# A change to a kernel

A Trainium2 kernel in raw Bass. Each change is traced through the code before it is run; then its result is given, and at the end why.

## The inputs

From the reference program:

~~~python
D_MODEL = 2048
BATCH = 1
SEQ = 256
DEPTH = 2
N_A_LAYERS = DEPTH // 2
N_B_LAYERS = DEPTH - N_A_LAYERS
RMS_EPS = 1e-6
E_A = D_MODEL
POOL_WINDOWS = (2, 4, 8, 16)
N_POOL_GROUPS = len(POOL_WINDOWS)
POOL_GROUP_DIM = E_A // N_POOL_GROUPS
HEAD_DIM = 128
HEADS_PER_GROUP = D_MODEL // HEAD_DIM
DILATED_PAIRS = ((128, 1), (512, 4), (2048, 16))
N_DIL_GROUPS = len(DILATED_PAIRS)
E_B = HEADS_PER_GROUP * HEAD_DIM
ROPE_THETA = 10000.0
NEG_INF = -1e30
N_A_LAYERS_2 = DEPTH // 2
N_B_LAYERS_2 = DEPTH - N_A_LAYERS_2
GM_WIDTH = 2 * D_MODEL
GM_GROUPS = 16
GM_GROUP_DIM = GM_WIDTH // GM_GROUPS
CHUNK = 128
N_HEADS = 16
QK_NOPE_DIM = 128
QK_ROPE_DIM = 64
V_HEAD_DIM = 128
Q_LORA_RANK = 512
KV_LORA_RANK = 512
ATTN_WIDTH = N_HEADS * V_HEAD_DIM
Q_BLOCK = 128
EPS = 1e-6
_drawn_inputs = setup_inputs
def setup_inputs(seed=0):
    out = dict(first_inputs(seed))
    for name, value in second_inputs(seed + 1).items():
        if name != "x":
            out[name + "_2"] = value
    return out
def setup_inputs(seed=0):
    import zlib
    import numpy as np
    out = dict(_drawn_inputs(seed))
    spreads = {}
    factors = {'norm_kv': 3.822,
     'norm_b': 3.725,
     'ada_b_2': 3.884,
     'norm_g_2': 8.0,
     'a_ln_g_2': 8.0,
     'a_ln_b_2': 8.0,
     'a_b_s_2': 3.958,
     'kv_ada_b_2': 8.0,
     'kv_norm_g_2': 8.0,
     'kv_g_kva_2': 23.758,
     'kv_g_kn_2': 24.285,
     'kv_g_kr_2': 27.996,
     'b_g_qa_2': 8.0,
     'b_g_qn_2': 26.569,
     'b_g_qr_2': 30.241}
    for name, (base, spread) in spreads.items():
        noise = np.random.default_rng([zlib.crc32(name.encode()), seed]).standard_normal(out[name].shape)
        drawn = base * np.exp(spread * noise) if base else spread * noise
        out[name] = __import__('jax').numpy.asarray(drawn.astype(out[name].dtype))
    for name, factor in factors.items():
        out[name] = (out[name] * factor).astype(out[name].dtype)
    return out
~~~

## The kernel

This version passes the check below. Parts that the changes do not touch are left out, as marked.

~~~python
from contextlib import ExitStack
import concourse.bass as bass
from concourse import mybir
ALU = mybir.AluOpType
ACT = mybir.ActivationFunctionType
AX_X = mybir.AxisListType.X
F32 = mybir.dt.float32
F32R = mybir.dt.float32r
P = 128
D = 2048
S = 256
NT = S // P
NB = 512
KC = D // P
CPU = 4
# ... lines 16 to 24 left out
PRODUCTS = [
# ... lines 26 to 30 left out
TURNS = [("xa", 8), ("pool", 8), ("ya", 8), ("xb", 8), ("k", 8), ("q", 32), ("xg", 8),
         ("yg", 16), ("xq", 8), ("ckv", 2), ("kr", 1), ("cq", 2), ("kn", 8), ("uq", 24)]
SMALLS = [("in_b", 80), ("xg", 1), ("gate0", 1), ("in_uz", 16), ("gate1", 1), ("uq", 48)]
def starts(table):
    at, out = 0, {}
# ... lines 36 to 39 left out
BLOCK0 = starts([(name, n) for name, n, _, _ in PRODUCTS])
UNIT0 = starts([(name, n * u) for name, n, _, u in PRODUCTS])
UNITS = sum(n * u for _, n, _, u in PRODUCTS)
TURN0, SMALL0 = starts(TURNS), starts(SMALLS)
HALF = CPU // 2 * NB
# ... lines 45 to 54 left out
HI0 = starts([("xa", 8), ("pool", 8), ("ya", 8), ("xb", 16), ("o", 8), ("xg", 8), ("yg", 16),
              ("ckv", 2), ("cq", 2), ("o2", 8)])
HEAD_STEPS = {2: [("scores", 0)], 4: [("turn", 0), ("scores", 1)], 5: [("weigh", 0)],
# ... lines 58 to 62 left out
        for part in head_steps.get(q, ()):
# ... lines 64 to 75 left out
LATENT_USES = {part: k for k, part in enumerate(part for q in range(6) for part in LATENT_STEPS[q])}
def read_out(b0):
    return 2 * (b0 // 2) + 4
def turn_read(g):
    return g // 2 + 2
def small_read(k):
    return k // 2 + 2
# ... lines 83 to 91 stand in the diff
VEC0 = starts(VECTORS)
NVEC = sum(n for _, n in VECTORS)
MOD0 = starts([("shift0", 16), ("scale0", 16), ("gate0", 16), ("kvshift", 16), ("kvscale", 16),
               ("shift1", 16), ("scale1", 16), ("gate1", 16)])
TAB0 = starts([("ident", 128), ("ones", 128), ("tri", 128), ("cos", 128), ("sin", 256), ("eps", 1)])
# ... lines 97 to 99 left out
        self.eng, self.sem, self.base, self.n = eng, sem, 0, 0
    def did(self, ins):
        ins.then_inc(self.sem, 1)
        self.n += 1
    def wait(self):
        self.eng.wait_ge(self.sem, self.base + self.n)
class Loop:
    def __init__(self, eng, times, chain=None, steps=0):
        self.eng, self.times, self.chain, self.steps = eng, times, chain, steps
    def __enter__(self):
        self.ctx = self.eng.Fori(0, self.times)
        j = self.ctx.__enter__()
        if self.chain is not None:
            self.before = self.chain.n
            self.chain.base = self.before + self.steps * j if self.steps else self.before
            self.chain.n = 0
        return j
    def __exit__(self, *exc):
        if self.chain is not None and exc[0] is None:
            assert self.chain.n == self.steps, f"the loop makes {self.chain.n} steps, not {self.steps}"
            self.chain.base, self.chain.n = 0, self.before + self.times * self.steps
        return self.ctx.__exit__(*exc)
# ... lines 122 to 125 left out
def build(nc, x, units, ada_units, vectors, tables, masks, pools, rope_2, spatial, norm_row, c_row, ln_rows, g_kr, g_qr, out):
    with ExitStack() as ctx:
        def sb(name, shape, dt=F32):
            return ctx.enter_context(nc.sbuf_tensor(name, shape, dt))
        def sem(name):
            return ctx.enter_context(nc.semaphore(name))
        res = sb("res", [P, NT, D])
        side = sb("side", [P, NT, D])
        side_flat = side[:].rearrange("p t n -> p (t n)")
        xa = [sb("xa_hi", [P, KC, S], F32R), sb("xa_lo", [P, KC, S], F32R)]
        xb = [sb("xb_hi", [P, KC, S], F32R), sb("xb_lo", [P, KC, S], F32R)]
        raw = [sb(f"raw{i}", [P, CPU * NB]) for i in range(2)]
# ... lines 138 to 143 left out
        values = wide[:, 16 * S:].rearrange("p (t n) -> p t n", t=NT)
        vmix = wide[:].rearrange("p (t n) -> p t n", t=NT)
# ... lines 146 to 150 left out
        small = sb("small", [P, 768])
# ... lines 152 to 157 left out
        ident, ones, tri = (tab[:, TAB0[n]:TAB0[n] + 128] for n in ("ident", "ones", "tri"))
# ... lines 159 to 162 left out
        mod = sb("mod", [P, 4 * ADA_BLOCKS])
# ... lines 164 to 166 left out
        stat = sb("stat", [P, 88])
# ... lines 168 to 170 left out
        bn = side_flat[:, 2048:2048 + NT * 8 * 6].rearrange("p (t n) -> p t n", t=NT)
        heads_out = side_flat[:, 0:NT * NB].rearrange("p (t n) -> p t n", t=NT)
        weighed = res
        q_t = side_flat[:, NT * NB:].rearrange("p (g s) -> p g s", g=4 * DIL)
        yrows = side_flat[:, 2048:3072].rearrange("p (t n) -> p t n", t=NT)
        ws_raw, ws = side_flat[:, 1024:1280], side_flat[:, 1280:1536]
        qn_t = ada_raw[0][:, 0:4 * S].rearrange("p (h s) -> p h s", h=4)
# ... lines 178 to 183 stand in the diff
            return a[:, start:start + n] if isinstance(start, int) else a[:, bass.ds(start, n)]
        def v(name, c=0, n=1):
            return vec[:, VEC0[name] + c:VEC0[name] + c + n]
        banks = [ctx.enter_context(nc.psum_tensor(f"bank{i}", [P, NB], F32)) for i in range(8)]
        turn_bank, small_bank = banks[4:6], banks[6:8]
# ... lines 189 to 197 left out
        factor_ready, scaled = sem("factor_ready"), sem("scaled")
        inv_ready, xa_ready = sem("inv_ready"), sem("xa_ready")
        raw_in = [sem(f"raw_in{i}") for i in range(2)]
        hi_done, lo_done, half_used = sem("hi_done"), sem("lo_done"), sem("half_used")
        bank_free = [sem(f"bank_free{i}") for i in range(2)]
        turned = sem("turned")
        hi_turned = sem("hi_turned")
        turn_free = [sem(f"turn_free{i}") for i in range(2)]
        small_done = sem("small_done")
# ... lines 207 to 215 left out
        mod_ready = sem("mod_ready")
        scores_ready, exp_ready, probs_ready = sem("scores_ready"), sem("exp_ready"), sem("probs_ready")
# ... lines 218 to 223 stand in the diff
        rows_out, rows_split = sem("rows_out"), sem("rows_split")
        spilled, reloaded = sem("spilled"), sem("reloaded")
# ... lines 226 to 229 left out
        def _(sp):
            def load_x(i):
                a, b = X_PIECES[i]
                sp.dma_start(res[:, :, a:b], x.rearrange("(t p) n -> p t n", p=P)[:, :, a:b]).then_inc(x_in[i], 16)
            load_x(0)
            sp.dma_start(tab[:, 0:P], tables[:, 0:P]).then_inc(ident_in, 16)
            load_x(1)
            def load_unit(n0, step=0, j=0):
                src = units[n0] if isinstance(j, int) else units[bass.ds(n0 + step * j, 1)].rearrange("u p n -> (u p) n")
                if n0 >= 2:
                    sp.wait_ge(lo_done, 2 * (n0 - 2) + 2 + 2 * step * j)
                sp.dma_start(raw[n0 % 2][:], src).then_inc(raw_in[n0 % 2], 16)
            def load_ada(m0, step=0, j=0):
                if m0 >= 2:
                    sp.wait_ge(ada_steps, m0 - 1 + step * j)
                src = ada_units[m0] if isinstance(j, int) else ada_units[bass.ds(m0 + step * j, 1)].rearrange("u p n -> (u p) n")
                sp.dma_start(ada_raw[m0 % 2][:], src).then_inc(ada_in[m0 % 2], 16)
            sp.dma_start(raw[0][:, HALF:], units[0][:, HALF:]).then_inc(raw_in[0], 16)
# ... lines 248 to 250 left out
            sp.dma_start(vec[:, KC:], vectors[:, KC:]).then_inc(vec_in, 16)
            load_x(4)
            sp.dma_start(tab[:, P:], tables[:, P:]).then_inc(tab_in, 16)
# ... lines 254 to 257 left out
            sp.dma_start(pool_tab, pools).then_inc(pool_in, 16)
# ... lines 259 to 272 left out
            n0, m0 = UNIT0["grp"] + 4, 8 * ADA0["out_a"] + 2
            for n in range(4):
                load_unit(n0 + n)
            sp.dma_start(mask[:], masks).then_inc(mask_in, 16)
            with Loop(sp, (UNIT0["in_b"] - UNIT0["out_a"]) // 2) as j:
                for i in range(2):
                    load_unit(UNIT0["out_a"] + 4 + i, 2, j)
                    load_ada(m0 + i, 2, j)
            n0, m0 = UNIT0["in_b"] + 4, 8 * ADA0["in_b"] + 2
            for j, table in enumerate(ADA_STEPS):
                for q in range(SET_UNITS if j < 4 else GATE_UNITS):
                    load_unit(n0)
                    n0 += 1
# ... lines 286 to 292 stand in the diff
            n0, m0 = UNIT0["out_g"] + 4, 8 * ADA0["out_g"] + 2
            sp.dma_start(mask[:, 0:640], rope_2).then_inc(mask_in, 16)
            with Loop(sp, (ADA_UNITS - m0) // 2) as j:
                for i in range(2):
                    load_unit(n0 + i, 2, j)
                    load_ada(m0 + i, 2, j)
            n0 += ADA_UNITS - m0
# ... lines 300 to 302 left out
            while n0 < UNIT0["in_q"]:
                sp.wait_ge(lo_done, 2 * (n0 - 2) + 2)
                dst, src = (a.rearrange("p (i n) -> p i n", i=2)[:, :, 0:CPU // 2 * width(n0)] for a in (raw[n0 % 2][:], units[n0]))
                sp.dma_start(dst, src).then_inc(raw_in[n0 % 2], 16)
# ... lines 307 to 311 left out
            for j in range(3):
                sp.wait_ge(res_ready, 8 + j + 1)
                sp.dma_start(out.rearrange("(t p) n -> p t n", p=P)[:, :, j * NB:(j + 1) * NB],
                             res[:, :, j * NB:(j + 1) * NB]).then_inc(stored, 16)
            for t in range(NT):
                sp.wait_ge(res_ready if t else last_added, 8 + 4 if t else 2)
                sp.dma_start(out[t * P:(t + 1) * P, 3 * NB:], res[:, t, 3 * NB:]).then_inc(stored, 16)
            sp.wait_ge(stored, 5 * 16)
        @block.gpsimd
        def _(pool):
# ... lines 322 to 327 left out
            with Loop(pool, 8) as j:
                pool.wait_ge(turned, TURN0["yg"])
# ... lines 330 to 344 left out
        def _(pe):
            def turn_ahead(g0, src, i, groups=8):
                g = i + 2
                if g < 8:
                    if src is res:
                        pe.wait_ge(x_in[X_PIECE_OF[g]], 16)
                    elif g % 2 == 0:
# ... lines 352 to 360 stand in the diff
                    pe.wait_ge(bank_free[b0 % 2], 2 * (b0 // 2) + 2 + bs * j)
                for n, q in enumerate(qs, n0):
                    slot = n % 2
                    if before is not None:
                        before(q)
# ... lines 366 to 371 stand in the diff
                        if by_chunk and c < 2:
                            if t == 0:
                                pe.wait_ge(lo_done if c else first_lo_done, 1)
                        elif cc % 2 == 0 and t == 0:
                            pe.wait_ge(lo_done, 2 * n + half + 1 + 2 * us * j)
# ... lines 377 to 385 stand in the diff
                            else:
# ... lines 387 to 398 stand in the diff
                        then(n - n0)
            def await_turn_bank(g0, gs=0, j=0):
                pe.wait_ge(turn_free[g0 % 2], g0 // 2 + 1 + gs // 2 * j)
            def turn(g0, pieces, gs=0, j=0, wait=True):
                bank = turn_bank[g0 % 2]
                if wait:
                    await_turn_bank(g0, gs, j)
# ... lines 406 to 408 left out
                last.then_inc(turned, 1)
# ... lines 410 to 412 left out
            def use(k0, ks=0, j=0):
                pe.wait_ge(small_free[k0 % 2], k0 // 2 + 1 + ks // 2 * j)
                return small_bank[k0 % 2]
            def turn_gates(name):
                at = MOD0[name]
                pe.wait_ge(mod_ready, (at + KC) // 4)
                pe.transpose(use(SMALL0[name])[0:KC, 0:P], mod[:, at:at + KC], ident).then_inc(small_done, 1)
            def turn_probs(bank, ready, heads, tile1):
# ... lines 421 to 423 left out
                last.then_inc(small_done, 1)
            def weigh(bank, k_probs, more, at):
# ... lines 426 to 429 left out
                pe.matmul(bank[:, P:2 * P], probs_t[:, 2 * P:3 * P], vals[1], start=False, stop=True)\
                    .then_inc(small_done, 1)
# ... lines 432 to 434 left out
                turn(TURN0["xa"] + g, tiles(res, 2 * P * g))
            def in_a(j, first):
# ... lines 437 to 443 left out
                for i in range(2):
                    g0 = TURN0["pool"] + i
                    bank = turn_bank[g0 % 2]
# ... lines 447 to 471 left out
                turn(TURN0["xb"] + g, tiles(res, 2 * P * g))
# ... lines 473 to 476 left out
            for b in range(4):
                product("out_a", b, xa, first_group=None if b else TURN0["ya"],
                        then=turn_last_gated if b == 0 else lambda q: turn_residual(2 * b - 2 + q) if q < 2 else None)
            def kv(j, first):
                product("kv", 0, xb, bs=2, us=8, j=j, first_group=TURN0["xb"] if first else None,
                        then=turn_last_residual if first else None)
# ... lines 483 to 492 left out
            def scores_1(h, k, j):
                for t, groups in ((0, (0, 1, 2)), (1, (0, 1)), (1, (2,))):
                    bank, n = use(k), (t + 1) * P
# ... lines 496 to 527 left out
            for j in range(4):
                for b in range(3):
                    product("in_b", 3 * j + b, xa, then=lambda q: set_step(j, 4 * b + q),
                            before=None if j or b else await_rows)
            for b in range(4):
                product("in_b", 12 + b, xa, then=lambda q: set_step(4, 4 * b + q))
            def await_heads(q):
                for i in range(2):
                    g = g0 + 24 + 2 * q + i
                    pe.wait_ge(turn_free[g % 2], g // 2 + 2)
            product("out_b", 0, xb, before=await_heads, then=lambda q: turn_heads(3) if q == 1 else None)
            def turn_sum(g):
                b0 = BLOCK0["out_b"] + g // 2
                pe.wait_ge(bank_free[b0 % 2], read_out(b0))
                turn(TURN0["xg"] + g, tiles(res, 2 * P * g))
            for b in range(1, 4):
                product("out_b", b, xb, qs=range(3) if b == 3 else None,
                        then=lambda q: turn_sum(2 * b - 2 + q) if q < 2 else None)
            product("out_b", 3, xb, qs=(3,), n0=15, by_tile=True)
            def turn_by_tile(g0, src, at, ready, values):
                for i in range(2):
                    await_turn_bank(g0 + i)
                for t in range(NT):
                    pe.wait_ge(ready, values[t])
                    for i in range(2):
                        for cc in range(2):
                            cols = src[:, t, at + (2 * i + cc) * P:at + (2 * i + cc + 1) * P]
# ... lines 555 to 572 stand in the diff
                k0 = SMALL0["in_uz"]
                product("in_uz", 0, xa, bs=2, us=8, j=j)
                if before is not None:
                    k = k0 + 1
                    pe.wait_ge(small_free[k % 2], small_read(k) + before)
                    for i in range(2):
                        turn(TURN0["yg"] + i, tiles(yrows, 2 * P * i), 2, before)
                product("in_uz", 1, xa, bs=2, us=8, j=j)
                pe.wait_ge(row_read, 5 + j)
                for t in range(NT):
                    bank = use(k0 + t, 2, j)
# ... lines 584 to 586 left out
                    last.then_inc(small_done, 1)
# ... lines 588 to 600 left out
                        product("out_g", 7, X, qs=(3,), n0=4 * 7 + 3, by_tile=True)
# ... lines 602 to 716 left out
        def _(act):
            steps = Chain(act, act_steps)
            def hi_half(n0, i, us=0, j=0):
                if i == 0:
                    act.wait_ge(raw_in[n0 % 2], 16 * (n0 // 2 + 1) + 8 * us * j)
                if n0 >= 2:
                    act.wait_ge(half_used, 2 * (n0 - 2) + i + 1 + 2 * us * j)
                act.activation(half_of(w_hi, n0, i), half_of(raw, n0, i), ACT.Copy).then_inc(hi_done, 1)
            def split_hi(n0, us=0, j=0):
                if n0 >= UNITS:
                    return
                for i in range(2):
                    hi_half(n0, i, us, j)
# ... lines 730 to 793 left out
            def chunk(X, c):
                return X[0][:, c, :] if isinstance(c, int) else X[0][:, bass.ds(c, 1), :].rearrange("p c s -> p (c s)")
# ... lines 796 to 909 left out
            def take_gate(b):
# ... lines 911 to 913 left out
                par = (GATE_BLOCK0 + b) % 2
# ... lines 915 to 946 left out
            def square_plain(b):
                b0 = BLOCK0["out_b"] + b
                act.wait_ge(bank_free[b0 % 2], read_out(b0))
# ... lines 950 to 953 left out
            def scaled_group(g):
                act.wait_ge(turned, TURN0["xg"] + g + 1)
                bank = turn_bank[(TURN0["xg"] + g) % 2]
                for cc in range(2):
                    c = 2 * g + cc
                    last = act.activation(side_flat[:, c * S:(c + 1) * S], bank[:, cc * S:(cc + 1) * S], ACT.Copy,
                                          scale=mul[:, 0, c:c + 1])
                last.then_inc(turn_free[(TURN0["xg"] + g) % 2], 1)
            for q in range(16):
                if q == 0:
                    act.wait_ge(gated, 4)
                    act.dma_start(res[:], held).then_inc(reloaded, 16)
                elif q == 4:
                    act.wait_ge(gain_ready, 1)
                if q < 15:
                    split_hi(UNIT0["out_b"] + q + 2)
                if q == 1:
                    split_heads(3)
                if q in (4, 8, 12):
                    b = q // 4 - 1
                    for t in range(NT):
                        square_weighted(b, t, block_sums[:, t, b:b + 1])
# ... lines 976 to 981 stand in the diff
                        steps.did(act.activation(block_sums[:, t, 0:3], block_sums[:, t, 0:3], ACT.Copy,
                                                 accum_out=stat[:, t:t + 1]))
# ... lines 984 to 987 left out
            for t in range(NT):
                square_weighted(3, t, stat[:, 68 + t:69 + t])
# ... lines 990 to 1012 stand in the diff
                steps.did(act.activation(plain_sums[:, t, :], plain_sums[:, t, :], ACT.Copy, accum_out=stat[:, 80 + t:81 + t]))
            steps.wait()
            act.activation(stat[:, 82:84], stat[:, 80:82], ACT.Sqrt, scale=1.0 / D, bias=eps).then_inc(rms_ready, 1)
            def modulated(src, g, k, shift, n):
                if n >= 2:
                    act.wait_ge(rows_split, 8 + n - 1)
                for cc in range(2):
                    c = 2 * g + cc
                    last = act.activation(rbuf[:, n % 2, cc * S:(cc + 1) * S], src[:, cc * S:(cc + 1) * S],
                                          ACT.Identity, bias=mod[:, MOD0[shift] + c:MOD0[shift] + c + 1],
                                          scale=mul[:, k, c:c + 1])
                    if n == 0 and cc == 0:
                        last.then_inc(chunk_hi, 1)
                last.then_inc(rows_out, 1)
# ... lines 1027 to 1032 stand in the diff
            peeled(act, 4, in_v, steps)
            def copy_gates(k):
                act.wait_ge(small_done, k + 1)
                act.activation(gate_cols[:], small_bank[k % 2][0:KC, 0:P], ACT.Copy).then_inc(small_free[k % 2], 1)
            copy_gates(SMALL0["gate0"])
# ... lines 1038 to 1040 left out
            def in_uz(j, before):
                par, ps = after("in_uz", 0, us=8, j=j)
                k = SMALL0["in_uz"] + 1
                act.wait_ge(small_free[k % 2], small_read(k) - 1 + j)
                for t in range(NT):
                    act.activation(ubuf[:, t, :], ps[t][:], ACT.Gelu_apprx_tanh).then_inc(bank_free[par], 1)
# ... lines 1047 to 1049 left out
                par, ps = after("in_uz", 1, us=8, j=j)
                for t in range(NT):
                    act.activation(rbuf[:, t, :], ps[t][:], ACT.Silu).then_inc(bank_free[par], 1)
# ... lines 1053 to 1101 left out
            for q in range(4):
                split_hi(n0 + q)
                late_modulated(q)
                if q == 1:
                    act.wait_ge(half_used, 2 * n0)
                    par, ps = BLOCK0["dkv"] % 2, [banks[2 * (BLOCK0["dkv"] % 2) + t] for t in range(NT)]
# ... lines 1108 to 1260 left out
        def _(dve):
            steps = Chain(dve, dve_steps)
            def lo_half(n0, i, us=0, j=0):
                dve.wait_ge(hi_done, 2 * n0 + i + 1 + 2 * us * j)
                dve.tensor_tensor(half_of(w_lo, n0, i), half_of(raw, n0, i), half_of(w_hi, n0, i), ALU.subtract)\
                    .then_inc(lo_done, 1)
            def split_lo(n0, us=0, j=0):
                if n0 >= UNITS:
                    return
                for i in range(2):
                    lo_half(n0, i, us, j)
            def add_ada(m0, ms=0, j=0):
                dve.wait_ge(ada_in[m0 % 2], 16 * (m0 // 2 + 1) + 8 * ms * j)
                c = m0 % 8 // 2
                if m0 % 2:
                    dve.wait_ge(ada_steps, m0 + ms * j)
                elif m0 >= 8 or not isinstance(j, int):
                    dve.wait_ge(mod_ready, m0 // 8 + ms // 8 * j)
                dve.tensor_tensor_reduce(out=ada_raw[m0 % 2][:], in0=ada_raw[m0 % 2][:],
                                         in1=silu_row[:, m0 % 2 * 2 * NB:(m0 % 2 + 1) * 2 * NB], scale=1.0,
                                         scalar=ada_acc[:, c:c + 1] if m0 % 2 else 0.0, op0=ALU.mult, op1=ALU.add,
                                         accum_out=ada_acc[:, c:c + 1]).then_inc(ada_steps, 1)
# ... lines 1283 to 1296 left out
            def take_ada(a0, as_=1, j=0):
                dve.wait_ge(ada_steps, 8 * a0 + 8 + 8 * as_ * j)
                dve.tensor_tensor(mod[:, bass.ds(4 * a0 + 4 * as_ * j, 4)], ada_acc[:],
                                  vec[:, bass.ds(VEC0["ada_b"] + 4 * a0 + 4 * as_ * j, 4)], ALU.add)\
                    .then_inc(mod_ready, 1)
            def chunk(X, i, c):
                return X[i][:, c, :] if isinstance(c, int) else X[i][:, bass.ds(c, 1), :].rearrange("p c s -> p (c s)")
# ... lines 1304 to 1344 left out
            def more_rows(b):
                at = slice(b * NB, (b + 1) * NB)
                for t in range(NT):
                    dve.tensor_scalar(side[:, t, at], res[:, t, at], stat[:, 4 + t:5 + t], None, ALU.mult).then_inc(rows_begun, 1)
            def rope(ps, b0, bs=0, j=0, pieces=tuple((t, at) for t in range(NT) for at in (0, S))):
                free = bank_free[b0 % 2]
                h2 = HD // 2
                for t, at in pieces:
# ... lines 1353 to 1360 left out
                    if at:
                        ins.then_inc(free, 1)
                        dve.wait_ge(free, read_out(b0) - 1 + t + bs * j)
# ... lines 1364 to 1372 left out
            def add_gated(b0, gates, blocks, at):
# ... lines 1374 to 1379 left out
                dve.wait_ge(bank_free[b0 % 2], read_out(b0))
                for t in range(NT):
                    cols = at_(res[:, t, :], at, NB)
                    last = dve.tensor_tensor(cols, cols, rbuf[:, t, :], ALU.add)
                last.then_inc(res_ready, 1)
            def add_last_out():
                n0, m0, b0 = UNIT0["out_g"] + 28, 8 * ADA0["out_g"] + 28, BLOCK0["out_g"] + 7
                for q in range(3):
                    split_lo(n0 + 2 + q)
# ... lines 1389 to 1395 stand in the diff
                    dve.tensor_tensor(res[:, t, 3 * NB:], res[:, t, 3 * NB:], rbuf[:, t, :], ALU.add)\
                        .then_inc(res_ready if t else last_added, 1)
# ... lines 1398 to 1442 left out
            def in_a(j, first):
                for b in range(2):
                    splits("in_a", b, 8, j, ada=8 * ADA0["in_a"] + 4 * b, skip=first * (1 if b else 4),
                           then={3: lambda: take_ada(ADA0["in_a"], j=j)} if b else None)
# ... lines 1447 to 1449 left out
            for j in range(4):
                par, ps = after("grp", j, units_of=1)
# ... lines 1452 to 1469 left out
            n0, m0 = UNIT0["out_a"] + 2, 8 * ADA0["out_a"]
# ... lines 1471 to 1564 left out
            def set_step(j, q, m):
                n = UNIT0["in_b"] + SET_UNITS * j + q + 2
                now, before = (HEAD_STEPS.get(i, ()) if j else () for i in (q, q - 1))
# ... lines 1568 to 1603 left out
            m0 = 8 * ADA0["in_b"]
# ... lines 1605 to 1613 left out
            def add_tile(b, t):
                b0 = BLOCK0["out_b"] + b
                dst = res[:, t, b * NB:(b + 1) * NB]
                dve.tensor_tensor(dst, dst, banks[2 * (b0 % 2) + t][:], ALU.add).then_inc(bank_free[b0 % 2], 1)
            def gain(k, name, scale):
                return dve.scalar_tensor_tensor(out=mul[:, k, :], in0=mod[:, MOD0[scale]:MOD0[scale] + KC], scalar=1.0,
                                                in1=v(name, 0, KC), op0=ALU.add, op1=ALU.mult)
            def weigh_tile(b, t):
                b0 = BLOCK0["out_b"] + b
                dve.wait_ge(root_row, 2)
                dve.wait_ge(bank_free[b0 % 2], read_out(b0) - 1 + t)
                if b:
# ... lines 1626 to 1631 stand in the diff
                    dve.wait_ge(mod_ready, MOD0["gate0"] // 4)
# ... lines 1633 to 1645 stand in the diff
                    for t in range(NT):
                        if q == 15 and t == 0:
                            dve.wait_ge(tile_done, 1)
                        else:
                            dve.wait_ge(half_used, 2 * (n0 + q + 1))
                        add_tile(q // 4, t)
                        weigh_tile(q // 4, t)
            for t in range(NT):
                dve.wait_ge(rms_ready if t else tile_rms, 3 if t else 1)
                steps.did(dve.reciprocal(stat[:, 4 + t:5 + t], stat[:, 2 + t:3 + t]))
# ... lines 1656 to 1702 stand in the diff
                        dve.wait_ge(rows_out if cc else chunk_hi, 1 if cc else 2)
                        src = rbuf[:, 0, cc * S:(cc + 1) * S]
                        steps.did(dve.tensor_copy(X[0][:, c + cc, :], src))
                        steps.wait()
                        dve.tensor_tensor(X[1][:, c + cc, :], src, X[0][:, c + cc, :], ALU.subtract)\
                            .then_inc(rows_split if cc else chunk_lo, 1)
# ... lines 1709 to 1714 left out
                dve.tensor_tensor(lo, src, hi, ALU.subtract).then_inc(rows_split, 1)
            def in_v(j, first):
                if first:
                    dve.wait_ge(rms_ready, 4)
                    steps.did(dve.reciprocal(stat[:, 84:86], stat[:, 82:84]))
                    steps.wait()
                    dve.wait_ge(row_in, 32)
# ... lines 1722 to 1728 stand in the diff
                for t in range(NT):
                    cols = at_(res[:, t, :], NB * j, NB)
                    last = dve.scalar_tensor_tensor(out=cols, in0=cols, scalar=stat[:, 84 + t:85 + t], in1=at_(rows, NB * j, NB),
                                                    op0=ALU.mult, op1=ALU.mult)
                last.then_inc(row_read, 1)
            peeled(dve, 4, in_v, steps, 2)
# ... lines 1735 to 1744 left out
            def in_uz(j, before, last_half):
                k0 = SMALL0["in_uz"]
                cols = bass.ds(NB * j, NB)
                par, ps = after("in_uz", 0, us=8, j=j, ada=8 * ADA0["in_uz"])
# ... lines 1749 to 1768 left out
                splits("in_uz", 1, 8, j, ada=8 * ADA0["in_uz"] + 4,
                       then={3: lambda: take_ada(ADA0["in_uz"], j=j)})
# ... lines 1771 to 1952 left out
            for b in range(4):
# ... lines 1954 to 1957 left out
                if b < 3:
                    dve.wait_ge(half_used, 2 * (UNIT0["out_q"] + (7, 8, 12)[b]))
                    add_gated(OUT_BLOCKS[b], 2, 8 + b, b * NB)
            for t in range(NT):
# ... lines 1962 to 1968 stand in the diff
                    .then_inc(res_ready if t else last_added, 1)
def constants():
    import numpy as np
    f32 = np.float32
    at = np.arange(S)
# ... lines 1974 to 1999 left out
def kernel(**inputs):
# ... lines 2001 to 2016 left out
    out_b, out_q = units(a["w_out_b"][0], NB, CPU), units(a["b_w_out_2"][0], NB, CPU)
# ... lines 2018 to 2062 left out
~~~

## The check

Each version is built for the chip and then run in the instruction-level simulator with its race detector on. The run must end, and the outputs must be finite and agree with the reference within bounds. A version can fail by a data race, a semaphore race, a deadlock, NaN or inf, wrong values, a read of memory that it has not written, or a refusal by the build. The simulator fills memory that was never written with NaN and refuses most reads of bytes that still belong to an earlier tile.

## Change 1, to the kernel above

~~~diff
--- before.py
+++ after.py
@@ -83,9 +83,11 @@
 ADA_BLOCKS = (3 * D + 2 * D + 3 * D) // NB
 ADA_UNITS = ADA_BLOCKS * 8
 ADA0 = {"in_a": 0, "out_a": 4, "kv": 6, "in_b": 10, "out_b": 14, "in_v": 16, "in_uz": 20, "out_g": 28}
-ADA_STEPS = [{0: 1, 1: 2, 2: 1, 3: 1, 4: 1, 5: 1, 6: 1, 7: 2, 10: 1}] + 3 * [{1: 2, 7: 1, 10: 1}] + \
-    [{1: 1, 3: 1, 7: 1, 10: 2, 11: 1, 12: 1, 14: 2}]
-assert sum(sum(table.values()) for table in ADA_STEPS) == 32
+ADA_AHEAD = 4
+GROUP_ORDER = (2, 3, 4, 5, 6, 7, 0, 1)
+ADA_STEPS = [{0: 1, 1: 2, 2: 1, 3: 1, 4: 1, 5: 1, 6: 1, 7: 2, 8: 1, 10: 1}] + \
+    [{1: 2, 7: 1, 10: 1}] + 2 * [{1: 2, 3: 1, 7: 1, 10: 1}] + [{1: 1, 3: 1, 7: 1, 9: 1, 10: 2, 11: 1, 12: 1, 14: 2}]
+assert sum(sum(table.values()) for table in ADA_STEPS) == 32 + ADA_AHEAD
 VECTORS = [("norm_a", 16), ("scale_a", 16), ("norm_kv", 16), ("norm_b", 16),
            ("norm_f", 16), ("norm_g0", 16), ("norm_g1", 16), ("kv_norm_g", 16), ("b_s", 16), ("g_kva", 4), ("g_qa", 4), ("g_kn", 1), ("g_qn", 1),
            ("ada_b", 4 * ADA_BLOCKS)]
@@ -178,6 +180,9 @@
         qr_t = ada_raw[1][:, 0:4 * S].rearrange("p (h s) -> p h s", h=4)
         kr_twice = small[:, 512:768].rearrange("p (t n) -> p t n", t=NT)
         kr_t, squares = silu_row[:, 4 * S:5 * S], silu_row[:, 0:2 * NB].rearrange("p (t n) -> p t n", t=NT)
+        shift_sum = small[:, 256:768]
+        ones_r = xb[0][:, 0, 0:P]
+        shift_sums = [a[:, 2:4, :].rearrange("p c s -> p (c s)") for a in xb]
         def row_group(g):
             return (rbuf, ubuf)[g // 2 % 2][:, g % 2, :]
         def at_(a, start, n):
@@ -218,6 +223,9 @@
         ws_ready = sem("ws_ready")
         gate_out, gate_in, tile_done = sem("gate_out"), sem("gate_in"), sem("tile_done")
         tile_rms, chunk_hi, chunk_lo = sem("tile_rms"), sem("chunk_hi"), sem("chunk_lo")
+        early_hi, early_lo, first_read = sem("early_hi"), sem("early_lo"), sem("first_read")
+        shift_summed, shift_hi, shift_split = sem("shift_summed"), sem("shift_hi"), sem("shift_split")
+        first_values = sem("first_values")
         kn_rms, kn_ready = sem("kn_rms"), sem("kn_ready")
         uq_rms, uq_ready = sem("uq_rms"), sem("uq_ready")
         v_stats = sem("v_stats")
@@ -286,7 +294,15 @@
                     for _ in range(table.get(q, 0)):
                         load_ada(m0)
                         m0 += 1
-            with Loop(sp, (UNIT0["out_g"] - UNIT0["out_b"]) // 2) as j:
+            with Loop(sp, 7) as j:
+                for i in range(2):
+                    load_unit(n0 + i, 2, j)
+                    load_ada(m0 + i, 2, j)
+            n0, m0 = n0 + 14, m0 + 14
+            for _ in range(ADA_AHEAD):
+                load_unit(n0)
+                n0 += 1
+            with Loop(sp, (UNIT0["out_g"] + 4 - n0) // 2) as j:
                 for i in range(2):
                     load_unit(n0 + i, 2, j)
                     load_ada(m0 + i, 2, j)
@@ -352,9 +368,11 @@
                         pe.wait_ge(rows_begun, 2 + g)
                     turn(g0 + g, tiles(src, 2 * P * g))
             def product(name, b, X, units_of=4, cols=NB, bs=0, us=0, j=0, first_group=None, chunk0=0, ahead=None,
-                        qs=None, n0=None, then=None, b0=None, split=None, before=None, mid=None, by_tile=False, first=0, by_chunk=False, ahead_at=0):
+                        qs=None, n0=None, then=None, b0=None, split=None, before=None, mid=None, by_tile=False, first=0, by_chunk=False, ahead_at=0,
+                        ends=None, between=None, by_half=False, read=None, first_at=0):
                 b0 = BLOCK0[name] + b if b0 is None else b0
                 qs = range(units_of) if qs is None else qs
+                ends = (0, CPU * units_of - 1) if ends is None else ends
                 n0 = UNIT0[name] + b * units_of if n0 is None else UNIT0[name] + n0
                 ps = [banks[2 * (b0 % 2) + t] for t in range(NT)]
                 if qs[0] == 0:
@@ -366,6 +384,8 @@
                     order = [(cc, t) for cc in range(CPU) for t in range(NT)]
                     if by_tile:
                         order.sort(key=lambda ct: ct[1])
+                    elif by_half:
+                        order.sort(key=lambda ct: (ct[0] // 2, ct[1]))
                     for cc, t in order:
                         c = CPU * q + cc
                         half, at = cc // 2, cc // 2 * HALF + cc % 2 * cols
@@ -377,9 +397,11 @@
                         hi, lo = (w[slot][:, at:at + cols] for w in (w_hi, w_lo))
                         if ahead is not None and c % 2 == ahead_at and t == 0:
                             turn_ahead(*ahead, c // 2)
-                        if first and c == 0 and t == 0:
+                        if read is not None and c == ends[0]:
+                            pe.wait_ge(read, t + 1)
+                        if first and c == first_at and t == 0:
                             pe.wait_ge(chunk_lo, first)
-                        elif first_group is not None and (c % 2 == 0 or first and c == 1) and t == 0:
+                        elif first_group is not None and (c % 2 == 0 or first and c == first_at + 1) and t == 0:
                             g = first_group + c // 2
                             if split is None:
                                 pe.wait_ge(turn_free[g % 2], g // 2 + 2)
@@ -387,12 +409,14 @@
                                 pe.wait_ge(rows_split, split(c // 2))
                         xh, xl = (X[i][:, chunk0 + c, t * P:(t + 1) * P] for i in range(2))
                         for k, (l, r) in enumerate(((xh, hi), (xh, lo), (xl, hi))):
-                            last = pe.matmul(ps[t][:, 0:cols], l, r, start=c == 0 and k == 0,
-                                             stop=c == CPU * units_of - 1 and k == 2)
+                            last = pe.matmul(ps[t][:, 0:cols], l, r, start=c == ends[0] and k == 0,
+                                             stop=c == ends[1] and k == 2)
                         if t == NT - 1 and cc % 2:
                             last.then_inc(half_used, 1)
                         elif by_tile and t == 0 and cc == CPU - 1:
                             last.then_inc(tile_done, 1)
+                            if between is not None:
+                                between()
                         if mid is not None and t == NT - 1:
                             mid(q, cc)
                     if then is not None:
@@ -555,18 +579,40 @@
                             last = pe.transpose(turn_bank[(g0 + i) % 2][:, cc * S + t * P:cc * S + (t + 1) * P], cols, ident)
                         if t:
                             last.then_inc(turned, 1)
-            b0 = BLOCK0["out_b"] + 3
-            turn_by_tile(TURN0["xg"] + 6, res, 3 * NB, bank_free[b0 % 2], (read_out(b0) - 1, read_out(b0)))
-            bank = use(SMALL0["xg"])
-            for t in range(NT):
-                pe.wait_ge(factor_ready, t + 1)
-                last = pe.matmul(bank[:, t * P:(t + 1) * P], ones, small[:, t * P:(t + 1) * P], start=True, stop=True)
-            last.then_inc(small_done, 1)
+            def turn_last(t):
+                b0, g0 = BLOCK0["out_b"] + 3, TURN0["xg"] + 6
+                pe.wait_ge(bank_free[b0 % 2], read_out(b0) - 1 + t)
+                for i in range(2):
+                    if t == 0:
+                        await_turn_bank(g0 + i)
+                    for cc in range(2):
+                        cols = res[:, t, 3 * NB + (2 * i + cc) * P:3 * NB + (2 * i + cc + 1) * P]
+                        last = pe.transpose(turn_bank[(g0 + i) % 2][:, cc * S + t * P:cc * S + (t + 1) * P], cols, ident)
+                    if t:
+                        last.then_inc(turned, 1)
+            def turn_and_spread():
+                turn_last(1)
+                bank = use(SMALL0["xg"])
+                for t in range(NT):
+                    pe.wait_ge(factor_ready, t + 1)
+                    last = pe.matmul(bank[:, t * P:(t + 1) * P], ones, small[:, t * P:(t + 1) * P], start=True, stop=True)
+                last.then_inc(small_done, 1)
+            def add_shift(q):
+                if q == 3:
+                    pe.wait_ge(shift_split, 1)
+                    for t in range(NT):
+                        for part in shift_sums:
+                            pe.matmul(banks[2 * (BLOCK0["in_v"] % 2) + t][:], ones_r, part, start=False, stop=False)
+            turn_last(0)
+            pe.wait_ge(early_lo, 2)
+            product("in_v", 0, xa, qs=(0,), n0=0, by_tile=True, between=turn_and_spread, ends=(0, CPU - 1))
+            product("in_v", 0, xa, qs=(1, 2, 3), n0=1, before=add_shift, first_group=TURN0["xg"],
+                    split=lambda g: GROUP_ORDER.index(g) + 1, first=1, first_at=CPU, by_half=True, read=first_read,
+                    ends=(CPU, 4 * CPU - 1))
             def in_v(j, first):
-                for i in range(2):
-                    now = first and i == 0
-                    product("in_v", i, xa, bs=2, us=8, j=j, first_group=TURN0["xg"] if now else None,
-                            split=lambda g: g + 1, first=1 if now else 0)
+                for i in range(int(first), 2):
+                    product("in_v", i, xa, bs=2, us=8, j=j, first_group=TURN0["xg"] if first else None,
+                            split=lambda g: GROUP_ORDER.index(g) + 1 if g < 2 else 8)
             peeled(pe, 4, in_v)
             turn_gates("gate0")
             def in_uz(j, before):
@@ -976,6 +1022,10 @@
                     square_plain(b)
                 if q >= 4 and q % 4 < 2:
                     scaled_group(2 * (q // 4) - 2 + q % 4)
+                if q in (5, 6):
+                    for c in (2 * (q - 5), 2 * (q - 5) + 1):
+                        last = act.activation(chunk(xa, c), side_flat[:, c * S:(c + 1) * S], ACT.Copy)
+                    last.then_inc(early_hi, 1)
                 if q == 14:
                     act.wait_ge(squared, 2 * 3)
                     for t in range(NT):
@@ -990,23 +1040,40 @@
                 act.wait_ge(squared, 2 * 3 + t + 1)
                 act.activation(stat[:, 2 + t:3 + t], stat[:, 68 + t:69 + t], ACT.Sqrt, scale=1.0 / D,
                                bias=stat[:, 66 + t:67 + t]).then_inc(rms_ready if t else tile_rms, 1)
-                if t == 0:
-                    hi_half(UNIT0["in_v"] + 1, 0)
-            for g in (6, 7):
-                scaled_group(g)
-            for g in range(8):
-                act.wait_ge(scaled, g + 1)
+                hi_half(UNIT0["in_v"] + 1, t)
+            scaled_group(6)
+            def read_first(t):
+                act.wait_ge(half_used if t else tile_done, 2 * (UNIT0["in_v"] + 1) if t else 2)
+                act.activation(vmix[:, t, 0:NB], banks[2 * (BLOCK0["in_v"] % 2) + t][:], ACT.Copy, scale=stat[:, 4 + t:5 + t])\
+                    .then_inc(first_read, 1)
+            act.wait_ge(factor_ready, 2)
+            read_first(0)
+            for p, g in enumerate(GROUP_ORDER):
+                if p == 6:
+                    act.wait_ge(half_used, 2 * (UNIT0["in_v"] + 1))
+                act.wait_ge(scaled, p + 1)
                 for cc in range(2):
                     c = 2 * g + cc
                     last = act.activation(chunk(xa, c), row_group(g)[:, cc * S:(cc + 1) * S], ACT.Identity,
                                           bias=mod[:, MOD0["shift0"] + c:MOD0["shift0"] + c + 1])
-                    if c == 0:
+                    if p == 0 and cc == 0:
                         last.then_inc(chunk_hi, 1)
                 last.then_inc(hi_turned, 1)
-                if g == 1:
-                    hi_half(UNIT0["in_v"] + 1, 1)
-                if g in (3, 5):
-                    split_hi(UNIT0["in_v"] + 2 + (g - 3) // 2)
+                if p == 0:
+                    scaled_group(7)
+                    read_first(1)
+                elif p == 1:
+                    hi_half(UNIT0["in_v"] + 2, 0)
+                elif p == 2:
+                    hi_half(UNIT0["in_v"] + 2, 1)
+                    act.wait_ge(half_used, 2 * (UNIT0["out_b"] + 16))
+                    act.wait_ge(shift_summed, 1)
+                    act.activation(ones_r, ones, ACT.Copy)
+                    act.activation(shift_sums[0], shift_sum, ACT.Copy).then_inc(shift_hi, 1)
+                elif p == 3:
+                    hi_half(UNIT0["in_v"] + 3, 0)
+                elif p == 4:
+                    hi_half(UNIT0["in_v"] + 3, 1)
             act.wait_ge(rows_split, 8)
             square_plain(3)
             for t in range(NT):
@@ -1027,6 +1094,11 @@
             def in_v(j, first):
                 for b in range(2):
                     par, ps = after("in_v", b, us=8, j=j, skip=2 * first * (b == 0))
+                    if first and b == 0:
+                        for t in range(NT):
+                            act.wait_ge(bank_free[par], read_out(BLOCK0["in_v"]) - 1 + t)
+                            act.activation(vmix[:, t, 0:NB], vmix[:, t, 0:NB], ACT.Gelu_apprx_tanh).then_inc(first_values, 1)
+                        continue
                     for t in range(NT):
                         act.activation(at_(vmix[:, t, :], 2 * NB * j + b * NB, NB), ps[t][:], ACT.Gelu_apprx_tanh)\
                             .then_inc(bank_free[par], 1)
@@ -1389,7 +1461,7 @@
                     add_ada(m0 + q)
                 dve.wait_ge(res_ready, 7)
                 for t in range(NT):
-                    dve.wait_ge(half_used if t else tile_done, 2 * (n0 + 4) if t else 2)
+                    dve.wait_ge(half_used if t else tile_done, 2 * (n0 + 4) if t else 3)
                     dve.tensor_tensor(rbuf[:, t, :], banks[2 * (b0 % 2) + t][:], rows[:, 3 * NB:], ALU.mult)\
                         .then_inc(bank_free[b0 % 2], 1)
                     dve.wait_ge(bank_free[b0 % 2], read_out(b0) - 1 + t)
@@ -1626,6 +1698,24 @@
                     dve.wait_ge(squared, 2 * b - 1 + t)
                 dve.tensor_tensor(rbuf[:, t, :], res[:, t, b * NB:(b + 1) * NB], rows[:, b * NB:(b + 1) * NB], ALU.mult)\
                     .then_inc(weighted, 1)
+            def early_rows(g):
+                dve.wait_ge(early_hi, g + 1)
+                for c in (2 * g, 2 * g + 1):
+                    last = dve.tensor_tensor(chunk(xa, 1, c), side_flat[:, c * S:(c + 1) * S], chunk(xa, 0, c), ALU.subtract)
+                last.then_inc(early_lo, 1)
+            def add_shift(c):
+                n = UNIT0["in_v"]
+                src = raw[n % 2][:, c // 2 * HALF + c % 2 * NB:c // 2 * HALF + (c % 2 + 1) * NB]
+                shift = mod[:, MOD0["shift0"] + c:MOD0["shift0"] + c + 1]
+                if c == 0:
+                    dve.wait_ge(raw_in[n % 2], 16 * (n // 2 + 1))
+                    steps.did(dve.tensor_scalar(shift_sum, src, shift, None, ALU.mult))
+                elif c < CPU - 1:
+                    steps.did(dve.scalar_tensor_tensor(out=shift_sum, in0=src, scalar=shift, in1=shift_sum, op0=ALU.mult, op1=ALU.add))
+                else:
+                    dve.scalar_tensor_tensor(out=shift_sum, in0=src, scalar=shift, in1=shift_sum, op0=ALU.mult, op1=ALU.add)\
+                        .then_inc(shift_summed, 1)
+                steps.wait()
             n0, m0 = UNIT0["out_b"], 8 * ADA0["out_b"]
             for q in range(16):
                 if q == 2:
@@ -1633,13 +1723,20 @@
                     steps.did(gain(0, "norm_g0", "scale0"))
                     steps.wait()
                     dve.tensor_tensor(mul[:, 0, :], mul[:, 0, :], v("norm_f", 0, KC), ALU.mult).then_inc(gain_ready, 1)
-                if q != 15:
+                if q == 14:
+                    lo_half(n0 + 16, 0)
+                    for c in range(CPU):
+                        add_shift(c)
+                    lo_half(n0 + 16, 1)
+                elif q != 15:
                     split_lo(n0 + 2 + q)
                     if q == 1:
                         split_heads(3)
-                    add_ada(m0 + q)
-                if q == 7:
-                    take_ada(ADA0["out_b"])
+                    add_ada(m0 + ADA_AHEAD + q)
+                if q in (6, 8):
+                    early_rows((q - 6) // 2)
+                if q in (3, 11):
+                    take_ada(ADA0["out_b"] + q // 8)
                 if q % 4 == 3:
                     if q == 3:
                         dve.wait_ge(reloaded, 16)
@@ -1656,47 +1753,46 @@
                 steps.wait()
                 dve.tensor_scalar(small[:, t * P:(t + 1) * P], ident, stat[:, 4 + t:5 + t], None, ALU.mult)\
                     .then_inc(factor_ready, 1)
+                lo_half(UNIT0["in_v"] + 1, t)
             kf = SMALL0["xg"]
             factor = small_bank[kf % 2][:, 0:S].rearrange("p (k s) -> p k s", k=1).to_broadcast([P, 2, S])
-            def scale_group(g):
+            def scale_group(p):
+                g = GROUP_ORDER[p]
                 tg = TURN0["xg"] + g
                 dve.wait_ge(turn_free[tg % 2], tg // 2 + 2)
-                if g >= 4:
-                    dve.wait_ge(rows_split, g - 3)
+                if p >= 4:
+                    dve.wait_ge(rows_split, p - 3)
                 dve.tensor_tensor(row_group(g).rearrange("p (k s) -> p k s", k=2),
                                   side_flat[:, 2 * g * S:2 * (g + 1) * S].rearrange("p (k s) -> p k s", k=2),
                                   factor, ALU.mult).then_inc(scaled, 1)
-            def lo_group(g):
+            def lo_group(p):
+                g = GROUP_ORDER[p]
                 for cc in range(2):
                     c = 2 * g + cc
-                    if c == 0:
+                    if p == 0 and cc == 0:
                         dve.wait_ge(chunk_hi, 1)
                     else:
-                        dve.wait_ge(hi_turned, HI0["xg"] + g + 1)
+                        dve.wait_ge(hi_turned, HI0["xg"] + p + 1)
                     last = dve.scalar_tensor_tensor(out=chunk(xa, 1, c), in0=row_group(g)[:, cc * S:(cc + 1) * S],
                                                     scalar=mod[:, MOD0["shift0"] + c:MOD0["shift0"] + c + 1],
                                                     in1=chunk(xa, 0, c), op0=ALU.add, op1=ALU.subtract)
-                    if c == 0:
+                    if p == 0 and cc == 0:
                         last.then_inc(chunk_lo, 1)
-                    if g == 7 and cc == 0:
+                    if p == 7 and cc == 0:
                         last.then_inc(small_free[kf % 2], 1)
                 last.then_inc(rows_split, 1)
             dve.wait_ge(small_done, kf + 1)
-            for g in range(2):
-                scale_group(g)
-            for g in range(8):
-                lo_group(g)
-                if g < 2:
-                    lo_half(UNIT0["in_v"] + 1, g)
-                if g < 6:
-                    scale_group(g + 2)
-                if g in (3, 5):
-                    n = (g - 3) // 2
-                    split_lo(UNIT0["in_v"] + 2 + n)
-                    add_ada(m0 + 15 + n)
-                    if n == 0:
-                        take_ada(ADA0["out_b"] + 1)
-            add_ada(m0 + 17)
+            for p in range(2):
+                scale_group(p)
+            for p in range(8):
+                lo_group(p)
+                if p < 6:
+                    scale_group(p + 2)
+                if 1 <= p < 5:
+                    lo_half(UNIT0["in_v"] + 2 + (p - 1) // 2, (p - 1) % 2)
+                if p == 4:
+                    dve.wait_ge(shift_hi, 1)
+                    dve.tensor_tensor(shift_sums[1], shift_sum, shift_sums[0], ALU.subtract).then_inc(shift_split, 1)
             def split_rows(X, c, n):
                 if n == 0:
                     for cc in range(2):
@@ -1722,7 +1818,13 @@
                 for b in range(2):
                     par, ps = after("in_v", b, us=8, j=j, ada=8 * ADA0["in_v"] + 4 * b, skip=2 * first * (b == 0),
                                     then={3: lambda: take_ada(ADA0["in_v"], j=j)} if b else None)
-                    dve.wait_ge(bank_free[par], read_out(BLOCK0["in_v"] + b) + 2 * j)
+                    if first and b == 0:
+                        for t in range(NT):
+                            dve.tensor_tensor(vmix[:, t, 0:NB], ps[t][:], vmix[:, t, 0:NB], ALU.add).then_inc(bank_free[par], 1)
+                        dve.wait_ge(bank_free[par], read_out(BLOCK0["in_v"]))
+                        dve.wait_ge(first_values, 2)
+                    else:
+                        dve.wait_ge(bank_free[par], read_out(BLOCK0["in_v"] + b) + 2 * j)
                     for t in range(NT):
                         last = dve.bn_stats(at_(bn[:, t, :], 6 * b + 12 * j, 6), at_(vmix[:, t, :], b * NB + 2 * NB * j, NB))
                     steps.did(last)
@@ -1962,7 +2064,7 @@
                 if t:
                     dve.wait_ge(half_used, 2 * UNITS)
                 else:
-                    dve.wait_ge(tile_done, 3)
+                    dve.wait_ge(tile_done, 4)
                 steps.did(dve.tensor_tensor(rbuf[:, t, :], banks[2 * (OUT_BLOCKS[3] % 2) + t][:], rows[:, 3 * NB:], ALU.mult))
                 steps.wait()
                 dve.tensor_tensor(res[:, t, 3 * NB:], res[:, t, 3 * NB:], rbuf[:, t, :], ALU.add)\
~~~

### Trace

1. The hunks, in order.
 - Constants: `ADA_AHEAD`, `GROUP_ORDER`, `ADA_STEPS` regrouped to 36 entries.
 - Aliases: `shift_sum` in `small[:, 256:768]`; `ones_r` and `shift_sums` in `xb`.
 - Nine new semaphores.
 - SP: a loop of 7 pairs, four bare unit loads, then a shorter loop.
 - `product`: `ends`, `between`, `by_half`, `read`, `first_at`.
 - PE: `turn_last`, `turn_and_spread`, `add_shift`; `in_v` block 0 split into unit 0 and units 1 to 3.
 - ACT in out_b: at q 5 and 6, copies from `side_flat` to `xa[0]` chunks 0 to 3.
 - ACT tail: `read_first` into `vmix`, the group order, shift sums.
 - ACT in_v: in-place Gelu of `vmix`.
 - `tile_done` waits 2→3 and 3→4.
 - DVE: `early_rows`, `add_shift`, moved `add_ada`/`take_ada`, group order, the sum into `vmix`.

2. SP counts. The tables sum 12+4+5+5+10 = 36, which meets the assert. After in_b, m0 = 82+36 = 118 and n0 = out_b+4. Seven pairs give 132 and out_b+18; four bare loads give out_b+22. ADA blocks 14 to 28 pair with 112 units, so 94 remain, 47 trips, and m0 ends at 226 = 8·28+2, the constant used next. DVE does 36 in in_b (80 to 115), then `m0 + ADA_AHEAD + q` for q 0 to 13, which is 116 to 129; in_v with skip 2 continues at 130. Load 118+k waits for step 117+k, made at DVE q = k; load 132 waits for 131 steps, the one for 130. No cycle.

3. Do the takes precede reuse of `ada_acc`? At q=3 entry 119 is done and `take_ada(14)` waits for 120; entry 120 at q=4 waits `mod_ready` 15. At q=11 `take_ada(15)` waits for 128, and entry 128 at q=12 waits 16. These agree. The in_b takes are in left-out lines.

4. PE opening of in_v. Unit 0 runs tile 0, increments `tile_done` to 2 (out_b made 1), then `turn_and_spread`. `turn_last(1)` waits for DVE's second add of out_b block 3, which needs only out_b's last `half_used`. `factor_ready` 2 depends on the two rms values, and ACT gets there without in_v. `hi_half(in_v+1, t)` needs only out_b's last unit. Thus no cycle; later values 3 and 4 match the shifted count.

5. Is the bank restarted before its partial sum is read? Unit 1 has `ends=(CPU, ...)`, so c=4 clears the bits, after `pe.wait_ge(read, t + 1)`. `first_read` 1 follows tile 0 and 2 follows `half_used` 2·(in_v+1). The shift matmuls are `start=False` after units 1 and 2 and before unit 3's stop, so they add. The result is r·(unit 0) + shift·W + the rest, the intended sum.

6. Group order. `row_group` repeats with g mod 4; order 2,3,4,5,6,7,0,1 makes p and p+4 share a slot, and `scale_group(p)` waits `rows_split` p-3. First trip: g=2 uses `ubuf` slot 0. Middle trip: p=4, g=6 waits for 1. Last: p=7, g=1 waits for 4. Chunks 0 to 3 are overwritten at p=6 and p=7, only after `half_used` 2·(in_v+1). PE c=4 waits `chunk_lo`, c=5 waits `rows_split` 1, c=6 waits 2; block 1 waits 7, 8, then 8. Closed.

7. Weight halves: ACT writes in_v+2 at p=1,2 and in_v+3 at p=3,4; DVE follows at the same p. In_v+3 waits on `half_used` of in_v+1, which needs groups 2 and 3 and `first_read` 2, all at p 0 and 1. No cycle.

8. `add_shift` on DVE: does raw survive? SP refills after `lo_done` of both halves, and `lo_half(n0 + 16, 1)` is issued after all four sums on a queue the Trainium skill states is strict FIFO. Each of the first three sums is counted by `steps.did` and waited on. `ones_r` and `shift_sums` overwrite `xb` after `half_used` 2·(out_b+16), out_b's end. Other users of `small[:, 256:768]` at that time are in left-out lines.

9. `vmix`: ACT writes it, DVE adds after `after(...)` (PE finished, which waited on `first_read`), ACT then waits on `bank_free` from that add before Gelu, and DVE waits `first_values` 2 before `bn_stats`. Ordered at each hand-over.

10. The early copies on ACT. `scaled_group(0)` at q=4 writes `side_flat[:, 0:512]`; its last write increments only `turn_free`. At q=5 ACT runs `act.activation(chunk(xa, c), side_flat[:, c * S:(c + 1) * S], ACT.Copy)` for c=0,1. At q=5 `scaled_group(1)` writes columns 512 to 1023, read at q=6. Does a wait order these reads behind those writes?
 - q=5: `split_hi(out_b+7)` waits `raw_in` and `half_used` of unit out_b+5, whose hi halves were issued at q=3. `scaled_group(1)` waits `turned` xg+2, PE's turn after unit out_b+5. Neither follows the q=4 activation.
 - q=6: `split_hi(out_b+8)` waits `half_used` of out_b+6, whose hi was issued at the start of q=4. It does not follow the q=5 writes.
 - `turn_free` of these groups is waited on by PE for groups 2 and 3, at block 2, and by DVE much later; ACT never waits on it here.

11. Does issue order suffice? The Trainium skill's Vector page states that a same-engine read after write needs a semaphore, includes a stale ScalarE accumulator output used as the next op's `scale`, and records that one intervening DVE op removed staleness on silicon. That is measurement, not an ordering relation. Intervening ACT operations exist here (scaled_group(1) at q=5, two hi halves at q=6). The kernel's own ACT stream nevertheless waits in such distant cases: at q=14 `act.wait_ge(squared, 2 * 3)` guards `block_sums` written up to q=12. DVE likewise waits on its own `bank_free` in `weigh_tile`. The copies have no such wait.

12. The DVE side: `early_rows` waits `early_hi` and reads `side_flat` and `xa[0]`. That orders it behind the copies and, by ACT's FIFO, behind the scaling. Only the ACT-to-ACT pair stays open.

13. Weighing. Counts, PSUM restarts and slot reuse close. The one unclosed access is the ACT read of `side_flat` chunks 0 to 3 after ACT's own writes, unordered by any semaphore on every schedule. A race detector that holds same-engine dependencies to a wait should report it early in out_b; one that accepts FIFO order would let it through. The forecast is a data race, with moderate confidence.

Verdict before the run: it fails with a data race (chance of passing: 40 in 100).

### Result

The version failed with a data race.

~~~text
RaceCondition: Single-core race (core 0)
READ(side) without proper synchronization with prior op WRITE(side) which is Activation instruction #554, but this READ is only synchronized with Activation instructions through #553.
Prior Instruction I-10589 : ACT Activation wait:S[turned]>=73 out=[dt.float32@side_set:[[4096, 128], [1, 256]]] in=[dt.float32@bank4_set:[[512, 128], [1, 256]], 0, dt.float32@mul_set:[[48, 128], [1, 1]], 0] func=ActivationFunctionType.Copy 
Current Instruction I-10599 : ACT Activation out=[dt.float32r@xa_hi_set:[[4096, 128], [1, 256]]] in=[dt.float32@side_set:[[4096, 128], [1, 256]], 0, 1, 0] func=ActivationFunctionType.Copy 
~~~

## Trying a fix

Step 10 found it. In the message, instruction #554, I-10589, is `scaled_group(0)`'s first write: its `turned>=73` is `TURN0["xg"] + 1`, with `TURN0["xg"]` at 72. I-10599 is the q=5 copy of chunk 0, synchronized only through #553. The q=6 copies repeat the slip.

~~~diff
--- before.py
+++ after.py
@@ -1024,4 +1024,6 @@
                     scaled_group(2 * (q // 4) - 2 + q % 4)
                 if q in (5, 6):
+                    g = TURN0["xg"] + q - 5
+                    act.wait_ge(turn_free[g % 2], turn_read(g))
                     for c in (2 * (q - 5), 2 * (q - 5) + 1):
                         last = act.activation(chunk(xa, c), side_flat[:, c * S:(c + 1) * S], ACT.Copy)
~~~

`turn_read` gives 38 for turns 72 and 73, the count their last scaling writes bring to `turn_free[0]` and `turn_free[1]`. Both writes precede the waits on ACT, so no deadlock arises, and the next increments of those semaphores come at q=8 and 9, after the waits. The remaining risk is a second fault, likely in left-out users of `small` or in the longer in_v chain, hidden by this early stop. Chance of passing: 77 in 100.

The patched version passed the check.

The pass confirms the patch for both copies in the simulator, though the q = 6 wait was not tested alone, and the patched version was not run on a chip. It cures the fault: ACT waits for the completion of the writes it reads, and the early copies stay.

## Why change 1 failed

The rule behind the message: the checker wants a wait or an explicit drain even between two ACT instructions when the later one reads what the earlier one wrote. Before the change, the printed reader of these scaled groups was DVE in `scale_group`, behind its own `turn_free` wait.

Chip harm is unclear (not run). The Vector page calls same-engine read-after-write unsafe, yet reports that one intervening DVE op removed staleness. Five printed activations lie between these two, and that measurement does not cover this ACT pair.

The trace in hindsight. The forecast was right. Step 10 decided it, and step 11 correctly refused to let issue order count.

Step 1 is false where it says "Nine new semaphores"; the printed lines add seven (`early_hi`, `early_lo`, `first_read`, `shift_summed`, `shift_hi`, `shift_split`, `first_values`). It bears on nothing.

Step 11's claim about `squared` guarding `block_sums` rested on left-out lines, as did step 8's doubt on `small[:, 256:768]`. Step 13's doubt, whether the checker accepts FIFO order on ACT, is settled: it does not accept it in place of a wait for this read after write. The patched version passes with all other lines unchanged, so the check raises nothing against the unseen users in step 8.

To carry over. When a change makes an engine read back SBUF that it wrote itself, find an explicit drain of that engine between the write and the read, or a wait on that engine there for a semaphore raised by the write, by a later compute instruction of that engine, or by another engine's instruction issued after a wait for one of these; a wait for work that does not follow the write does not count.
